# A change to a kernel

A Trainium2 kernel in raw Bass. Each change is traced through the code before it is run; then its result is given, and at the end why.

## The inputs

From the reference program:

~~~python
D_MODEL = 2048
BATCH = 1
SEQ = 256
DEPTH = 1
CHUNK = 64
SSM_EXPAND = 2
D_INNER = SSM_EXPAND * D_MODEL
SSM_HEAD_DIM = 64
SSM_HEADS = D_INNER // SSM_HEAD_DIM
SSM_GROUPS = 8
SSM_STATE = 128
CONV_K = 4
CONV_DIM = D_INNER + 2 * SSM_GROUPS * SSM_STATE
ATT_HEAD_DIM = 64
ATT_HEADS = D_MODEL // ATT_HEAD_DIM
ATT_KV_HEADS = 8
WINDOW = 128
WINDOW_CHUNKS = WINDOW // CHUNK
REL_BUCKETS = 32
REL_MAX_DIST = 128
D_FF = 4 * D_MODEL
EPS = 1e-6
Z_OFF = 0
XBC_OFF = Z_OFF + D_INNER
DT_OFF = XBC_OFF + CONV_DIM
Q_OFF = DT_OFF + SSM_HEADS
K_OFF = Q_OFF + ATT_HEADS * ATT_HEAD_DIM
V_OFF = K_OFF + ATT_KV_HEADS * ATT_HEAD_DIM
GA_OFF = V_OFF + ATT_KV_HEADS * ATT_HEAD_DIM
GB_OFF = GA_OFF + D_MODEL
IN_COLS = GB_OFF + D_MODEL
kernel_name = 'hybrid_ssd_swa_sink_encoder'
_drawn_inputs = setup_inputs
def setup_inputs(seed: int = 0) -> dict:
    key = jax.random.key(seed)
    ks = jax.random.split(key, 20)
    f32 = jnp.float32
    def nrm(k, shape, fan_in):
        return jax.random.normal(k, shape, f32) * (fan_in ** -0.5)
    x = jax.random.normal(ks[0], (BATCH, SEQ, D_MODEL), f32)
    rel_table = jax.random.normal(ks[1], (REL_BUCKETS, ATT_HEADS), f32) * 0.5
    norm1_w = 1.0 + 0.05 * jax.random.normal(ks[2], (DEPTH, D_MODEL), f32)
    w_in = nrm(ks[3], (DEPTH, D_MODEL, IN_COLS), D_MODEL)
    conv_w = nrm(ks[4], (DEPTH, CONV_K, CONV_DIM), CONV_K)
    conv_b = 0.02 * jax.random.normal(ks[5], (DEPTH, CONV_DIM), f32)
    dt0 = jnp.exp(jax.random.uniform(ks[6], (DEPTH, SSM_HEADS), f32,
                                     math.log(1e-3), math.log(1e-1)))
    dt_bias = dt0 + jnp.log(-jnp.expm1(-dt0))
    a_log = jnp.log(jax.random.uniform(ks[7], (DEPTH, SSM_HEADS), f32, 1.0, 16.0))
    d_skip = 1.0 + 0.05 * jax.random.normal(ks[8], (DEPTH, SSM_HEADS), f32)
    ssm_norm_w = 1.0 + 0.05 * jax.random.normal(ks[9], (DEPTH, D_INNER), f32)
    sinks = 0.5 * jax.random.normal(ks[10], (DEPTH, ATT_HEADS), f32)
    w_proj_ssm = nrm(ks[11], (DEPTH, D_INNER, D_MODEL), D_INNER)
    w_proj_attn = nrm(ks[12], (DEPTH, ATT_HEADS * ATT_HEAD_DIM, D_MODEL), ATT_HEADS * ATT_HEAD_DIM)
    w_out = nrm(ks[13], (DEPTH, D_MODEL, D_MODEL), D_MODEL)
    norm2_w = 1.0 + 0.05 * jax.random.normal(ks[14], (DEPTH, D_MODEL), f32)
    w_up = nrm(ks[15], (DEPTH, D_MODEL, D_FF), D_MODEL)
    w_down = nrm(ks[16], (DEPTH, D_FF, D_MODEL), D_FF)
    final_norm_w = 1.0 + 0.05 * jax.random.normal(ks[17], (D_MODEL,), f32)
    return {'x': x, 'rel_table': rel_table, 'norm1_w': norm1_w, 'w_in': w_in,
            'conv_w': conv_w, 'conv_b': conv_b, 'dt_bias': dt_bias, 'a_log': a_log,
            'd_skip': d_skip, 'ssm_norm_w': ssm_norm_w, 'sinks': sinks,
            'w_proj_ssm': w_proj_ssm, 'w_proj_attn': w_proj_attn, 'w_out': w_out,
            'norm2_w': norm2_w, 'w_up': w_up, 'w_down': w_down,
            'final_norm_w': final_norm_w}
def setup_inputs(seed=0):
    import zlib
    import numpy as np
    out = dict(_drawn_inputs(seed))
    spreads = {}
    factors = {'conv_b': 4.045, 'd_skip': 9.565, 'sinks': 8.0}
    for name, (base, spread) in spreads.items():
        noise = np.random.default_rng([zlib.crc32(name.encode()), seed]).standard_normal(out[name].shape)
        drawn = base * np.exp(spread * noise) if base else spread * noise
        out[name] = jnp.asarray(drawn.astype(out[name].dtype))
    for name, factor in factors.items():
        out[name] = (out[name] * factor).astype(out[name].dtype)
    return out
~~~

## The kernel

This version passes the check below. Parts that the changes do not touch are left out, as marked.

~~~python
from contextlib import ExitStack
import numpy as np
import concourse.bass as bass
from concourse import mybir
F32 = mybir.dt.float32
F32R = mybir.dt.float32r
ALU = mybir.AluOpType
ACT = mybir.ActivationFunctionType
AX = mybir.AxisListType
P = 128
T = 256
TB = T // P
D = 2048
DI = 4096
L = 64
NCH = T // L
SSM_H, SSM_G, NST = 64, 8, 128
HPG = SSM_H // SSM_G
# ... lines 19 to 34 left out
KT = D // P
KPU = 2
UPC = KT // KPU
# ... lines 38 to 42 left out
C_CONVB = C_CONVW + 4 * CONV_T
# ... lines 44 to 46 left out
C_SKIP = C_SSMN + DI // P
C_SINK = C_SKIP + DI // P
C_DTB = C_SINK + ATT_H
C_ALOG = C_DTB + 1
C_ALL = C_ALOG + 1
K_ID = 0
K_MASK = K_ID + P
SW = 3 * P
# ... lines 55 to 57 left out
class Lin:
# ... lines 59 to 67 left out
    def times(self, m):
        return Lin(self.c * m, [(k * m, r) for k, r in self.terms])
# ... lines 70 to 72 left out
    def val(self):
        v = self.c
        for k, r in self.terms:
            v = r * k + v
        return v
def at(base, step, i):
    return Lin(base + step * i) if isinstance(i, int) else Lin(base).along(step, i)
def cut_at_off(i, size, off):
    return slice(off + i * size, off + (i + 1) * size) if isinstance(i, int) else bass.ds(i * size + off, size)
def cut_at(i, size):
    return slice(i * size, (i + 1) * size) if isinstance(i, int) else bass.ds(i * size, size)
class Chunk:
    def __init__(self, unit, units, number):
        self.unit = unit
# ... lines 87 to 99 left out
U_MLP = U_OUT + 4 * UPC
HALF_U = 8 * UPC + 4 * 2 * UPC
# ... lines 102 to 107 left out
def x_chunk(g):
    return Chunk(at(U_X, 2 * UPC, g), UPC, at(N_X, 2, g))
def z_chunk(g):
    return Chunk(at(U_X + UPC, 2 * UPC, g), UPC, at(N_X + 1, 2, g))
# ... lines 112 to 127 left out
def up_chunk(half, j, pair=None):
    unit = Lin(U_MLP + j * UPC).along(HALF_U, half)
    number = Lin(N_MLP + j).along(HALF_N, half)
    if pair is not None:
        unit, number = unit.along(2 * UPC, pair), number.along(2, pair)
# ... lines 133 to 135 left out
def build(nc, x, w_in, w_ssm, w_att, w_out, w_up, w_down, rel_table, fnorm, cols_in, consts_in, onehot_in, out):
    decay_rows = nc.dram_tensor("decay_rows", (2, SSM_H, SW), F32).ap()
    bias_skew = nc.dram_tensor("bias_skew", (ATT_H, L, LINE), F32).ap()
    ctx = ExitStack()
    with ctx:
        def sb(name, shape, dt=F32, stack=ctx):
            return stack.enter_context(nc.sbuf_tensor(name, shape, dt))
        def sem(name):
            return ctx.enter_context(nc.semaphore(name))
# ... lines 145 to 149 left out
        cols = sb("cols", [P, C_ALL])
# ... lines 151 to 153 left out
        mask = consts[:, K_MASK:K_MASK + SW]
        ones = consts[:, K_ONES:K_ONES + P]
        mix = ExitStack()
        y32 = sb("y32", [P, 32, T], stack=mix)
        qatt = sb("qatt", [P, KT, T], stack=mix)
        kdup = sb("kdup", [P, KV, L + T], stack=mix)
        v_win = sb("v_win", [P, NCH, CW], stack=mix)
        bias_g = sb("bias_g", [P, 4, WIN], stack=mix)
        cbm = sb("cbm", [P, SSM_G, SW], stack=mix)
        dec = [sb(f"dec{n}", [P, 4, SW], stack=mix) for n in range(2)]
        xraw = sb("xraw", [P, 4, 3 + T], stack=mix)
        xc = sb("xc", [P, 4, T], stack=mix)
        x_fm = sb("x_fm", [P, 4, T], stack=mix)
        xdt = sb("xdt", [P, TB, CW], stack=mix)
        probs = sb("probs", [P, TB, CW], stack=mix)
        probsT = sb("probsT", [P, TB, CW], stack=mix)
        tmcols = sb("tmcols", [P, 4, SSM_H], stack=mix)
# ... lines 171 to 177 stand in the diff
        bc = y32[:, 0:16, :]
        dtw = y32[0:SSM_H, 16:32, :]
        line_sb = y32[0:ATT_H, 31, 0:LINE]
        relt_sb = y32[0:BUCKETS, 30, 0:ATT_H]
        onehot_sb = y32[0:BUCKETS, 30, ATT_H:ATT_H + LINE]
        zs = xc
        sq = xdt[:, :, :].rearrange("p b (j t) -> p (b j) t", t=T)
        ms_g, rstd_g = sq[:, 2, :], sq[:, 3, :]
        mrg = ExitStack()
        y_lo = sb("y_lo", [P, 32, T], F32R, stack=mrg)
        att_lo = sb("att_lo", [P, KT, T], F32R, stack=mrg)
        sga = sb("sga", [P, TB, CW], stack=mrg)
        sgb = sb("sgb", [P, TB, CW], stack=mrg)
        y_hi = sb("y_hi", [P, 32, T], F32R, stack=mrg)
        att_hi = sb("att_hi", [P, KT, T], F32R, stack=mrg)
        merged = sb("merged", [P, TB, D], stack=mrg)
        mrg.close()
        mlp = ExitStack()
        h_tm = sb("h_tm", [P, TB, D], stack=mlp)
        u2 = sb("u2", [P, TB, D], stack=mlp)
        relu = sb("relu", [P, 4, T], stack=mlp)
        relu2 = sb("relu2", [P, 4, T], stack=mlp)
        fw = sb("fw", [P, D], stack=mlp)
        hT_hi = sb("hT_hi", [P, 32, T], F32R, stack=mlp)
        hT_lo = sb("hT_lo", [P, 32, T], F32R, stack=mlp)
        mlp.close()
        acc = [ctx.enter_context(nc.psum_tensor(f"acc{n}", [P, 2, 512], F32)) for n in range(2)]
        mp = ctx.enter_context(nc.psum_tensor("mp", [P, 4, 512], F32))
        loaded = [sem(f"loaded{n}") for n in range(RING)]
        hi_ready, lo_ready, unit_used = sem("hi_ready"), sem("lo_ready"), sem("unit_used")
        chunk_free = [sem(f"chunk_free{n}") for n in range(2)]
        x_loaded, small_loaded = sem("x_loaded"), sem("small_loaded")
        table_loaded = sem("table_loaded")
        ss_ready, stat_step, rstd_ready, xn_ready = sem("ss_ready"), sem("stat_step"), sem("rstd_ready"), sem("xn_ready")
        ln_ready, ln_step = sem("ln_ready"), sem("ln_step")
        tr_done, st_hi_done, st_lo_done = sem("tr_done"), sem("st_hi_done"), sem("st_lo_done")
        dt_step, dt_act, dt_ready = sem("dt_step"), sem("dt_act"), sem("dt_ready")
        dtT_done, tmcols_ready, rows_stored = sem("dtT_done"), sem("tmcols_ready"), sem("rows_stored")
        line_done, line_copied, skew_stored = sem("line_done"), sem("line_copied"), sem("skew_stored")
        pads_ready, kv_copied, kv_spread = sem("pads_ready"), sem("kv_copied"), sem("kv_spread")
# ... lines 218 to 232 stand in the diff
        relu_done, relu_sq, hT_hi_done, hT_lo_done = sem("relu_done"), sem("relu_sq"), sem("hT_hi_done"), sem("hT_lo_done")
        out_ready, stored = sem("out_ready"), sem("stored")
        def spread(ap, *dims):
            return bass.AP(ap.tensor, ap.offset, [list(ap.ap[0])] + [list(d) for d in dims])
        block = ctx.enter_context(nc.Block())
        @block.sync
        def _(sp):
            sp.dma_start(x_tm[:, 0, :], x[0:P, :]).then_inc(x_loaded, 16)
            sp.dma_start(x_tm[:, 1, :], x[P:T, :]).then_inc(x_loaded, 16)
            sp.dma_start(cols[:, :], cols_in).then_inc(small_loaded, 16)
            sp.dma_start(consts[:, :], consts_in).then_inc(small_loaded, 16)
            def unit(n, src):
# ... lines 245 to 248 left out
            def chunk(ch, w, col, row0=0):
                for u in range(ch.units):
# ... lines 251 to 253 left out
                    unit(ch.unit + u, src.rearrange("(k p) c -> p k c", p=P))
            for u in range(DT_UNITS):
                unit(Lin(u), w_in[u * (D // 2):(u + 1) * (D // 2), DT_OFF:DT_OFF + P].rearrange("(k p) c -> p k c", p=P))
# ... lines 257 to 262 left out
            chunk(x_chunk(0), w_in, XBC_OFF)
            with sp.Fori(0, SSM_G - 1) as g:
                chunk(z_chunk(g), w_in, g * CW + Z_OFF)
                chunk(next_x(g), w_in, g * CW + (XBC_OFF + CW))
            chunk(z_chunk(SSM_G - 1), w_in, Z_OFF + (SSM_G - 1) * CW)
# ... lines 268 to 284 left out
            for b in range(TB):
                sp.wait_ge(out_ready, b + 1)
                sp.dma_start(out[b * P:(b + 1) * P, :], u2[:, b, :]).then_inc(stored, 16)
            sp.wait_ge(stored, 16 * TB)
        @block.gpsimd
        def _(pool):
            pool.memset(kdup[:, :, 0:L], 0.0).then_inc(pads_ready, 1)
            pool.memset(v_win[0:L, 0, :], 0.0).then_inc(pads_ready, 1)
            pool.memset(xraw[:, :, 0:3], 0.0).then_inc(pads_ready, 1)
            def group_qkv(g):
                pool.tensor_copy(q_g[:, :, :], qatt[:, cut_at(g, 2), :]).then_inc(qkv_ready, 1)
                pool.tensor_copy(k_g[:, :], kdup[:, cut_at(g, 1), :].rearrange("p a t -> p (a t)")).then_inc(qkv_ready, 1)
# ... lines 297 to 310 stand in the diff
                pool.tensor_tensor(sq[:, 0, :], sq[:, 0, :], sq[:, 1, :], ALU.add).then_inc(folded, 1)
# ... lines 312 to 318 stand in the diff
                group_qkv(g + 1)
            group(SSM_G - 1)
        @block.scalar
        def _(act):
            def cut(n, count, hooks=None):
                for u in range(count):
                    for hook in (hooks or {}).get(u, ()):
                        hook()
                    m = n + u
                    slot = m.mod(RING)
                    act.wait_ge(loaded[slot], (m.over(RING) + 1).times(16).val())
                    if m.c >= RING:
                        act.wait_ge(unit_used, (m + (1 - RING)).val())
                    act.activation(w_hi[:, slot, :], raw[:, slot, :], ACT.Copy).then_inc(hi_ready, 1)
            def wait_full(ch):
                act.wait_ge(unit_used, ch.end.val())
            def cut_chunk(ch, hooks=None):
                cut(ch.unit, ch.units, hooks)
            def statistics(r, src):
                for b in range(TB):
# ... lines 339 to 341 left out
                act.activation(stat[:, 4:6], stat[:, 2:4], ACT.Ln).then_inc(ln_step, 1)
                act.wait_ge(ln_step, r + 1)
                act.activation(stat[:, 6:8], stat[:, 4:6], ACT.Exp, scale=-0.5).then_inc(ln_ready, 1)
            def u2_like(r):
                return (y32[:, 16:32, :].rearrange("p (b j) t -> p b (j t)", b=TB), u2, u2)[r]
            def stationary(r, wcol):
                for kp in range(KT // 2):
                    act.wait_ge(tr_done, 8 * r + kp + 1)
                    for j in range(2):
                        k = 2 * kp + j
                        src = mp[:, kp % 4, j * T:(j + 1) * T]
                        scale = 1.0 if wcol is None else cols[:, wcol + k:wcol + k + 1]
                        ins = act.activation(st_hi[:, k, :], src, ACT.Copy, scale=scale)
                        ins.then_inc(st_hi_done, 1)
# ... lines 356 to 362 left out
            def bias_line():
                act.wait_ge(line_done, 1)
                act.activation(line_sb, mp[0:ATT_H, 3, 0:LINE], ACT.Copy).then_inc(line_copied, 1)
# ... lines 366 to 368 left out
            def dt_bias():
                act.wait_ge(unit_used, DT_UNITS)
                act.activation(dtw[:, 0, :], mp[0:SSM_H, 0, 0:T], ACT.Identity,
                               bias=cols[0:SSM_H, C_DTB:C_DTB + 1]).then_inc(dt_act, 1)
                act.activation(smx[0:SSM_H, 0, 0:1], cols[0:SSM_H, C_ALOG:C_ALOG + 1], ACT.Exp).then_inc(dt_act, 1)
            def dt_exp():
                act.wait_ge(dt_step, 2)
                act.activation(dtw[:, 2, :], dtw[:, 1, :], ACT.Exp).then_inc(dt_act, 1)
            def dt_ln():
                act.wait_ge(dt_step, 3)
                act.activation(dtw[:, 4, :], dtw[:, 3, :], ACT.Ln).then_inc(dt_act, 1)
            def store_rows():
                act.wait_ge(dt_ready, 1)
                rows = dtw[:, 10:13, :].rearrange("h a t -> h (a t)")
                for half in range(2):
                    act.dma_start(decay_rows[half], rows[:, half * SW:(half + 1) * SW]).then_inc(rows_stored, 16)
            def load_decays(g):
                for n in range(2):
                    for half in range(2):
# ... lines 388 to 390 left out
                        act.dma_start(dec[n][half * L:(half + 1) * L, :, :], src).then_inc(dec_loaded, 16)
# ... lines 392 to 414 left out
            def queries_out(j):
                ch = q_chunk(j)
                wait_full(ch)
                act.activation(qatt[:, 4 * j:4 * j + 4, :], banks(ch), ACT.Copy, scale=HD ** -0.5).then_inc(chunk_free[ch.bank], 1)
            def conv_in(ch):
                wait_full(ch)
                act.activation(xraw[:, :, 3:3 + T], banks(ch), ACT.Copy).then_inc(chunk_free[ch.bank], 1)
            def conv_silu(k, dst):
                act.wait_ge(conv_done, (k + 1).val())
                act.activation(dst, xc[:, :, :], ACT.Silu).then_inc(silu_done, 1)
# ... lines 425 to 427 left out
            for j in range(1, 4):
                cut_chunk(bc_chunk(j), {3: [lambda: conv_in(bc_chunk(j - 1))],
                                        6: [lambda: conv_silu(Lin(j - 1), bc[:, 4 * (j - 1):4 * j, :])]})
            cut_chunk(q_chunk(0), {3: [lambda: conv_in(bc_chunk(3))], 6: [lambda: conv_silu(Lin(3), bc[:, 12:16, :])]})
            for j in range(1, 4):
                cut_chunk(q_chunk(j), {3: [lambda: queries_out(j - 1)]})
            def first_loads():
                act.wait_ge(rows_stored, 32)
                load_decays(0)
                act.wait_ge(skew_stored, 16)
                load_bias(0)
            cut_chunk(x_chunk(0), {3: [lambda: queries_out(3)], 4: [first_loads]})
            def mixers(g, last):
# ... lines 441 to 448 stand in the diff
                    act.activation(probs[:, :, :], probs[:, :, :], ACT.Exp).then_inc(exped, 1)
                def probsT_out():
                    act.wait_ge(pT_done, (it + 1).val())
                    act.activation(probsT[:, :, :], mp[:, 0:2, :], ACT.Copy).then_inc(pT_copied, 1)
                def z_silu():
                    wait_full(z)
                    act.activation(zs[:, :, :], banks(z), ACT.Silu).then_inc(chunk_free[1], 1)
                def square():
                    act.wait_ge(gated, (it + 1).val())
                    act.activation(sq, y32[:, cut_at(g, 4), :], ACT.Square).then_inc(squared, 1)
                def att_out():
                    act.wait_ge(pv_done, (it + 1).val())
                    act.activation(qatt[:, cut_at(g, 2), :], mp[:, 0, :].rearrange("p (j t) -> p j t", j=2),
# ... lines 462 to 470 stand in the diff
                def next_decays():
# ... lines 472 to 482 stand in the diff
            mixers(SSM_G - 1, True)
            def gate(ch, dst):
                wait_full(ch)
                act.activation(dst, acc[ch.bank][:, :, :], ACT.Sigmoid).then_inc(chunk_free[ch.bank], 1)
            def cut_y(part):
                if part == 0:
                    act.wait_ge(y_out, 4 * SSM_G)
                if part < 8:
                    dst, src = y_hi[:, cut_at(part, 4), :], y32[:, cut_at(part, 4), :]
                else:
                    dst, src = att_hi[:, cut_at(part - 8, 4), :], qatt[:, cut_at(part - 8, 4), :]
                act.activation(dst, src, ACT.Copy).then_inc(y_hi_done, 1)
            cut_chunk(gb_chunk(0), {3: [lambda: gate(ga_chunk(0), sga[:, :, :])] + [lambda p=p: cut_y(p) for p in range(0, 4)],
                                    5: [lambda p=p: cut_y(p) for p in range(4, 8)],
                                    7: [lambda p=p: cut_y(p) for p in range(8, 12)]})
            def merge_gates(j, last):
                cut_chunk(ssm_chunk(j), {3: [lambda: gate(gb_chunk(j), sgb[:, :, :])]})
                cut_chunk(att_chunk(j))
                if not last:
                    cut_chunk(next_ga(j))
                    def gate_a():
                        act.wait_ge(chunk_free[0], ssm_chunk(j).left.val())
                        gate(next_ga(j), sga[:, :, :])
                    def sgb_used():
                        act.wait_ge(mg_done, at(2, 2, j).val())
# ... lines 508 to 511 left out
            cut(out_chunk(0).unit, RING)
            act.wait_ge(mg_done, 8)
            for b in range(TB):
# ... lines 515 to 523 left out
            def up_hooks(half, j, pair=None):
# ... lines 525 to 530 left out
                def relu_():
                    wait_full(ch)
                    act.activation(relu[:, :, :], banks(ch), ACT.Relu).then_inc(chunk_free[ch.bank], 1)
# ... lines 534 to 554 left out
        def _(dve):
            def cut(n, count, hooks=None):
                for u in range(count):
                    for hook in (hooks or {}).get(u, ()):
                        hook()
                    m = n + u
                    slot = m.mod(RING)
                    dve.wait_ge(hi_ready, (m + 1).val())
                    dve.tensor_tensor(w_lo[:, slot, :], raw[:, slot, :], w_hi[:, slot, :], ALU.subtract).then_inc(lo_ready, 1)
# ... lines 564 to 567 left out
            def statistics(r, src, dst):
                dve.wait_ge(ss_ready, 2 * (r + 1))
                dve.tensor_scalar(stat[:, 2:4], stat[:, 0:2], 1.0 / D, EPS, ALU.mult, ALU.add).then_inc(stat_step, 1)
                dve.wait_ge(ln_ready, r + 1)
                y0, ms, t = stat[:, 6:8], stat[:, 2:4], stat[:, 8:10]
                dve.tensor_tensor(t, y0, y0, ALU.mult).then_inc(stat_step, 1)
                dve.wait_ge(stat_step, 4 * r + 2)
                dve.tensor_tensor(t, t, ms, ALU.mult).then_inc(stat_step, 1)
                dve.wait_ge(stat_step, 4 * r + 3)
                dve.tensor_scalar(t, t, -0.5, 1.5, ALU.mult, ALU.add).then_inc(stat_step, 1)
                dve.wait_ge(stat_step, 4 * r + 4)
                dve.tensor_tensor(stat[:, 10:12], y0, t, ALU.mult).then_inc(rstd_ready, 1)
                dve.wait_ge(rstd_ready, r + 1)
                if dst is not None:
                    for b in range(TB):
                        dve.tensor_scalar(dst[:, b, :], src[:, b, :], stat[:, 10 + b:11 + b], None, ALU.mult).then_inc(xn_ready, 1)
            def stationary(r, wcol):
                for kp in range(KT // 2):
                    for j in range(2):
# ... lines 587 to 589 left out
                        scale = 1.0 if wcol is None else cols[:, wcol + k:wcol + k + 1]
                        dve.scalar_tensor_tensor(st_lo[:, k, :], src, scale, st_hi[:, k, :],
                                                 ALU.mult, ALU.subtract).then_inc(st_lo_done, 1)
# ... lines 593 to 596 left out
            def step(ins, s, count):
                ins.then_inc(s, 1)
# ... lines 599 to 618 left out
            def cumulate():
# ... lines 620 to 631 left out
                s01, s12, s012 = smx[0:SSM_H, 2, 0:1], smx[0:SSM_H, 2, 1:2], smx[0:SSM_H, 2, 2:3]
# ... lines 633 to 639 left out
                lower, upper = rows[:, 0:SW].rearrange("h (c l) -> h c l", l=L), rows[:, SW:2 * SW].rearrange("h (c l) -> h c l", l=L)
                def put(dst, c, add, last=False):
                    if c is None:
                        ins = dve.memset(dst, 0.0)
                    elif add is None:
                        ins = dve.tensor_copy(dst, acs[:, c, :])
                    else:
                        ins = dve.tensor_scalar(dst, acs[:, c, :], add, None, ALU.add)
                    ins.then_inc(dt_ready if last else dt_step, 1)
                for k, (c, add) in enumerate([(0, None), (1, tot[0]), (2, s01), (3, s012), (2, None), (3, tot[2])]):
                    put(lower[:, k, :], c, add)
                for k, (c, add) in enumerate([(None, None), (1, None), (2, tot[1]), (3, s12), (None, None), (3, None)]):
# ... lines 652 to 658 stand in the diff
            def conv(k, tile0, ch):
                def half(t0):
                    def run():
                        if t0 == 0:
                            dve.wait_ge(chunk_free[ch.bank], ch.left.val())
                        base = k.times(15) + (4 * t0)
                        for tap in range(4):
                            for t in (t0, t0 + 1):
                                src = xraw[:, t, tap:tap + T]
                                wt = tile0 * 4 + (4 * t + C_CONVW + tap)
                                wcol = cols[:, cut_at(wt, 1)]
                                if tap == 0:
                                    ins = dve.tensor_scalar(xc[:, t, :], src, wcol, cols[:, cut_at(tile0 + (t + C_CONVB), 1)],
                                                            ALU.mult, ALU.add)
                                else:
                                    dve.wait_ge(conv_step, (base + (2 * (tap - 1) + (t - t0) + 1)).val())
                                    ins = dve.scalar_tensor_tensor(xc[:, t, :], src, wcol, xc[:, t, :], ALU.mult, ALU.add)
                                ins.then_inc(conv_done if (tap, t) == (3, 3) else conv_step, 1)
# ... lines 677 to 683 left out
            def mask_cb(g):
                dve.wait_ge(cb_done, g + 1)
                dve.tensor_tensor(cbm[:, g, :], mp[:, g % 4, 0:SW], mask, ALU.mult).then_inc(cbm_ready, 1)
            cut_chunk(q_chunk(1), {5: [lambda: mask_cb(0), lambda: mask_cb(1)], 6: [lambda: mask_cb(2), lambda: mask_cb(3)]})
            cut_chunk(q_chunk(2), {3: [lambda: mask_cb(4), lambda: mask_cb(5)], 4: [lambda: mask_cb(6), lambda: mask_cb(7)]})
            cut_chunk(q_chunk(3))
            cut_chunk(x_chunk(0))
# ... lines 691 to 707 stand in the diff
                    for e in range(2):
                        be = spread(bias_g[:, e, :], (0, TB), (2 * WIN, 2), (1, WIN))
                        ins = dve.tensor_tensor(probs[:, e, :].rearrange("p (b t k) -> p b t k", b=TB, t=2),
                                                mp[:, e, :].rearrange("p (b t k) -> p b t k", b=TB, t=2), be, ALU.add)
                    ins.then_inc(sm_step, 1)
                    dve.wait_ge(sm_step, (sm + 1).val())
                    dve.memset(probs[0:L, :, 0:2 * WIN].rearrange("p e (t k) -> p e t k", t=2)[:, :, :, 0:L], MASKED).then_inc(sm_step, 1)
# ... lines 715 to 723 stand in the diff
                def softmax_norm():
                    dve.wait_ge(exped, (it.times(2) + 2).val())
                    dve.tensor_reduce(den, pr, AX.X, ALU.add).then_inc(sm_step, 1)
                    dve.wait_ge(sm_step, (sm + 5).val())
                    dve.tensor_tensor(den, den, less, ALU.add).then_inc(sm_step, 1)
                    dve.wait_ge(sm_step, (sm + 6).val())
                    dve.reciprocal(rec, den).then_inc(sm_step, 1)
                    dve.wait_ge(sm_step, (sm + 7).val())
                    dve.tensor_tensor(pr, pr, spread(rec, (1, 8), (0, WIN)), ALU.mult).then_inc(probs_ready, 1)
                def times_dt():
                    dve.wait_ge(xT_done, (it + 1).val())
                    for blk in range(TB):
                        dts = spread(tmcols[:, blk, cut_at(g, HPG)], (1, HPG), (0, HD))
                        dve.tensor_tensor(xdt[:, blk, :].rearrange("p (h d) -> p h d", d=HD),
                                          mp[:, 2 + blk, :].rearrange("p (h d) -> p h d", d=HD), dts, ALU.mult).then_inc(xdt_ready, 1)
                yg = y32[:, cut_at(g, 4), :]
                def add_skip():
                    dve.wait_ge(y_done, (it + 1).val())
                    dve.wait_ge(silu_done, (it + 5).val())
                    for t in range(4):
                        src = mp[:, 2 + t // 2, (t % 2) * T:(t % 2 + 1) * T]
                        dve.scalar_tensor_tensor(yg[:, t, :], x_fm[:, t, :], cols[:, cut_at(g * 4 + (C_SKIP + t), 1)], src,
                                                 ALU.mult, ALU.add).then_inc(gate_step, 1)
                def gate():
                    dve.wait_ge(chunk_free[1], z.left.val())
                    dve.wait_ge(gate_step, at(4, 4, g).val())
                    dve.tensor_tensor(yg, yg, zs[:, :, :], ALU.mult).then_inc(gated, 1)
                def mean_square():
# ... lines 752 to 774 stand in the diff
            mixers(SSM_G - 1)
            def cut_y(part):
                dve.wait_ge(y_hi_done, part + 1)
                lo, full, hi, s = (y_lo, y32, y_hi, cut_at(part, 4)) if part < 8 else (att_lo, qatt, att_hi, cut_at(part - 8, 4))
                dve.tensor_tensor(lo[:, s, :], full[:, s, :], hi[:, s, :], ALU.subtract).then_inc(y_lo_done, 1)
            cut_chunk(gb_chunk(0), {4: [lambda p=p: cut_y(p) for p in range(0, 4)],
# ... lines 781 to 783 left out
            def merge(j, last):
                ssm, att = ssm_chunk(j), att_chunk(j)
                def mcols(b):
                    return merged[:, b, cut_at(j, CW)]
                def ssm_part():
                    wait_full(ssm)
                    dve.wait_ge(chunk_free[0], ssm.turn.val())
                    for b in range(TB):
                        dve.tensor_tensor(mcols(b), acc[0][:, b, :], sga[:, b, :], ALU.mult).then_inc(mg_step if b == 0 else chunk_free[0], 1)
                def att_part():
                    wait_full(att)
                    dve.wait_ge(chunk_free[1], att.turn.val())
                    for b in range(TB):
                        dve.tensor_tensor(sgb[:, b, :], acc[1][:, b, :], sgb[:, b, :], ALU.mult).then_inc(mg_step if b == 0 else chunk_free[1], 1)
                    dve.wait_ge(chunk_free[0], ssm.left.val())
                    dve.wait_ge(chunk_free[1], att.left.val())
                    for b in range(TB):
# ... lines 801 to 826 left out
            def cut_h(half, j, pair=None):
# ... lines 828 to 832 left out
                def run():
                    dve.wait_ge(hT_hi_done, (q + 1).val())
                    dve.tensor_tensor(hT_lo[:, tiles, :], relu2[:, :, :], hT_hi[:, tiles, :], ALU.subtract).then_inc(hT_lo_done, 1)
# ... lines 836 to 848 left out
            for b in range(TB):
                dve.scalar_tensor_tensor(u2[:, b, :], h_tm[:, b, :], stat[:, 10 + b:11 + b], fw[:, :],
                                         ALU.mult, ALU.mult).then_inc(out_ready, 1)
        @block.tensor
        def _(pe):
# ... lines 854 to 875 left out
            def feature_major(ch, hooks=None):
                start_chunk(ch)
                for u in range(ch.units):
                    for hook in (hooks or {}).get(u, ()):
                        hook()
                    m = ch.unit + u
                    slot = m.mod(RING)
                    pe.wait_ge(lo_ready, (m + 1).val())
                    for kk in range(KPU):
                        k = u * KPU + kk
                        for t in range(4):
                            ws = slice(kk * CW + t * P, kk * CW + (t + 1) * P)
                            o = acc[ch.bank][:, t // 2, (t % 2) * T:(t % 2 + 1) * T]
                            pe.matmul(o, w_hi[:, slot, ws], st_hi[:, k, :], start=(k == 0 and t % 2 == 0), stop=False, skip_group_check=True)
                            pe.matmul(o, w_hi[:, slot, ws], st_lo[:, k, :], start=False, stop=False, skip_group_check=True)
                            mm = pe.matmul(o, w_lo[:, slot, ws], st_hi[:, k, :], start=False, stop=(k == KT - 1), skip_group_check=True)
                    mm.then_inc(unit_used, 1)
            def transposes(r, src):
                for kp in range(KT // 2):
                    if kp >= 4:
                        pe.wait_ge(st_lo_done, KT * r + 2 * (kp - 3))
                    for j in range(2):
                        for b in range(TB):
                            k = 2 * kp + j
                            mm = pe.transpose(mp[:, kp % 4, j * T + b * P:j * T + (b + 1) * P], src[:, b, k * P:(k + 1) * P], ident)
# ... lines 901 to 905 left out
            for u in range(DT_UNITS):
                pe.wait_ge(lo_ready, u + 1)
                for kk in range(UE // P):
                    k = u * (UE // P) + kk
                    ws = slice(kk * P, (kk + 1) * P)
                    o = mp[:, 0, 0:T]
# ... lines 912 to 916 left out
            pe.matmul(mp[0:ATT_H, 3, 0:LINE], relt_sb, onehot_sb, start=True, stop=True).then_inc(line_done, 1)
            feature_major(K_CHUNK)
            def dt_transposes():
                pe.wait_ge(dt_ready, 1)
                for n, tile in enumerate((8, 9)):
                    for blk in range(TB):
                        mm = pe.transpose(mp[:, 2, (2 * n + blk) * SSM_H:(2 * n + blk + 1) * SSM_H],
                                          dtw[:, tile, blk * P:(blk + 1) * P], ident[0:SSM_H, 0:SSM_H])
                mm.then_inc(dtT_done, 1)
            token_major(V_CHUNK, st_hi, st_lo)
            feature_major(bc_chunk(0), {3: [dt_transposes]})
            for j in range(1, 4):
                feature_major(bc_chunk(j))
            feature_major(q_chunk(0))
# ... lines 931 to 937 stand in the diff
                            pe.wait_ge(cbm_ready, g - 3)
                        b_, c_ = bc[:, g, :], bc[:, SSM_G + g, :]
                        pe.matmul(mp[:, g % 4, 0:T], b_[:, 0:P], c_, start=True, stop=True)
                        pe.matmul(mp[:, g % 4, T:SW], b_[:, P:T], c_[:, P:T], start=True, stop=True).then_inc(cb_done, 1)
                return [run]
            feature_major(q_chunk(1), {1: cb_products(range(4)), 6: cb_products(range(4, 8))})
            feature_major(q_chunk(2))
            feature_major(q_chunk(3))
            feature_major(x_chunk(0))
            pe.wait_ge(cbm_ready, SSM_G)
            def mixers(g, last):
                it = at(0, 1, g)
                def scores_ready():
                    pe.wait_ge(qkv_ready, at(3, 3, g).val())
                def scores():
                    for b in range(TB):
                        for h in range(4):
                            ps = slice((h % 2) * HD, (h % 2 + 1) * HD)
                            for e in range(2):
                                c = 2 * b + e
                                at_ = (2 * b + h // 2) * WIN
                                mm = pe.matmul(mp[e * L:(e + 1) * L, h % 2, at_:at_ + WIN],
                                               q_g[ps, h // 2, c * L:(c + 1) * L], k_g[ps, c * L:c * L + WIN], start=True, stop=True)
                    mm.then_inc(scores_done, 1)
                def x_transposes():
                    pe.wait_ge(silu_done, (it + 5).val())
                    for blk in range(TB):
                        for t in range(4):
                            mm = pe.transpose(mp[:, 2 + blk, t * P:(t + 1) * P], x_fm[:, t, blk * P:(blk + 1) * P], ident)
                    mm.then_inc(xT_done, 1)
                def p_transposes():
                    pe.wait_ge(probs_ready, (it + 1).val())
                    for b in range(TB):
                        for h in range(4):
                            hs = slice(h * WIN, (h + 1) * WIN)
                            mm = pe.transpose(mp[:, b, hs], probs[:, b, hs], ident)
                    mm.then_inc(pT_done, 1)
                def ssd():
                    pe.wait_ge(xdt_ready, at(2, 2, g).val())
                    pe.wait_ge(mix_ready, at(2, 2, g).val())
                    for h in range(HPG):
                        t, hp = h // 2, slice((h % 2) * HD, (h % 2 + 1) * HD)
                        hs = slice(h * HD, (h + 1) * HD)
                        d = dec[h // 4][:, h % 4, :]
                        o = mp[hp, 2 + t // 2, (t % 2) * T:(t % 2 + 1) * T]
                        pe.matmul(o, xdt[:, 0, hs], d[:, 0:T], start=True, stop=False)
                        mm = pe.matmul(o[:, P:T], xdt[:, 1, hs], d[:, T:SW], start=False, stop=True)
                    mm.then_inc(y_done, 1)
                def weighted_values():
                    pe.wait_ge(pT_copied, (it + 1).val())
                    for c in range(NCH):
                        for e in range(2):
                            o = mp[e * HD:(e + 1) * HD, 0, :].rearrange("p (t q) -> p t q", t=2)[:, :, c * L:(c + 1) * L]
                            pt = probsT[:, e, :].rearrange("p (b t q) -> p b t q", b=2, t=2)[:, c // 2, :, (c % 2) * L:(c % 2 + 1) * L]
                            mm = pe.matmul(o, v_g[:, c, :], pt, start=True, stop=True)
                    mm.then_inc(pv_done, 1)
# ... lines 994 to 1001 stand in the diff
                    feature_major(next_x(g), hooks)
                pe.wait_ge(att_copied, (it + 1).val())
                pe.wait_ge(ms_ready, (it + 1).val())
            with pe.Fori(0, SSM_G - 1) as g:
                mixers(g, False)
            mixers(SSM_G - 1, True)
# ... lines 1008 to 1024 left out
            with pe.Fori(0, 2) as half:
                with pe.Fori(0, 4) as pair:
                    for j in range(2):
                        feature_major(up_chunk(half, j, pair))
                def all_h():
                    pe.wait_ge(hT_lo_done, at(8, 8, half).val())
                pe.wait_ge(hT_lo_done, at(7, 8, half).val())
# ... lines 1032 to 1041 left out
def kernel(x, rel_table, norm1_w, w_in, conv_w, conv_b, dt_bias, a_log, d_skip, ssm_norm_w, sinks,
# ... lines 1043 to 1052 left out
    cols = np.concatenate([
# ... lines 1054 to 1078 left out
~~~

## The check

Each version is built for the chip and then run in the instruction-level simulator with its race detector on. The run must end, and the outputs must be finite and agree with the reference within bounds. A version can fail by a data race, a semaphore race, a deadlock, NaN or inf, wrong values, a read of memory that it has not written, or a refusal by the build. The simulator fills memory that was never written with NaN and refuses most reads of bytes that still belong to an earlier tile. The race detector takes semaphore waits and drains, with what follows from them, as order. Queue order serves between TensorE's matmuls and transposes, except in the row-tile case below; on another engine it does not order a compute instruction's write after an earlier compute instruction's read, whatever the distance. It also counts as data races, when nothing orders them, two engines on one PSUM bank and 32-partition quadrant, reads included; two matmuls from different row tiles of one tiling mode into one bank and quadrant; and two Pool instructions in which different Q7 cores both read or both write the same 16 partitions, the cores being counted from each operand's start partition. A wait on an engine's compute instruction covers its earlier compute instructions. Most reads of SBUF or PSUM bytes last written under another tensor's name are refused, padding included.

## Change 1, to the kernel above

~~~diff
--- before.py
+++ after.py
@@ -171,7 +171,6 @@
         q_g = sb("q_g", [P, 2, T], stack=mix)
         k_g = sb("k_g", [P, L + T], stack=mix)
         v_g = sb("v_g", [P, NCH, HD], stack=mix)
-        cb_g = sb("cb_g", [P, SW], stack=mix)
         smx = sb("smx", [P, 5, 8], stack=mix)
         mix.close()
         x_tm = y32[:, 0:16, :].rearrange("p (b j) t -> p b (j t)", b=TB)
@@ -218,15 +217,15 @@
         q_copied = sem("q_copied")
         xraw_ready, conv_step, conv_done, silu_done = sem("xraw_ready"), sem("conv_step"), sem("conv_done"), sem("silu_done")
         cb_done, cbm_ready = sem("cb_done"), sem("cbm_ready")
-        dec_loaded, clamped, dec_exp, mix_ready = sem("dec_loaded"), sem("clamped"), sem("dec_exp"), sem("mix_ready")
+        dec_loaded, dec_exp, mix_ready = sem("dec_loaded"), sem("dec_exp"), sem("mix_ready")
         bias_loaded = sem("bias_loaded")
         scores_done, sm_step, shifted, exped = sem("scores_done"), sem("sm_step"), sem("shifted"), sem("exped")
         probs_ready, pT_done, pT_copied = sem("probs_ready"), sem("pT_done"), sem("pT_copied")
         pv_done, att_copied = sem("pv_done"), sem("att_copied")
         xT_done, xdt_ready, y_done, z_ready = sem("xT_done"), sem("xdt_ready"), sem("y_done"), sem("z_ready")
         gate_step, gated, squared, sumsq_done = sem("gate_step"), sem("gated"), sem("squared"), sem("sumsq_done")
-        cb_step, fold_step, folded = sem("cb_step"), sem("fold_step"), sem("folded")
-        gn_step, ms_ready, gn_ln, rstd0_ready, y_out = sem("gn_step"), sem("ms_ready"), sem("gn_ln"), sem("rstd0_ready"), sem("y_out")
+        fold_step, folded = sem("fold_step"), sem("folded")
+        gn_step, ms_ready, root_g_ready, y_out = sem("gn_step"), sem("ms_ready"), sem("root_g_ready"), sem("y_out")
         y_hi_done, y_lo_done = sem("y_hi_done"), sem("y_lo_done")
         qkv_ready, mg_step, mg_done = sem("qkv_ready"), sem("mg_step"), sem("mg_done")
         h_loaded, h_step, fw_loaded = sem("h_loaded"), sem("h_step"), sem("fw_loaded")
@@ -297,14 +296,6 @@
                 pool.tensor_copy(v_g[:, :, :], v_win[:, :, cut_at(g, HD)]).then_inc(qkv_ready, 1)
             def group(g):
                 it = at(0, 1, g)
-                pool.wait_ge(dec_exp, (it.times(2) + 1).val())
-                pool.tensor_copy(cb_g[:, :], cbm[:, cut_at(g, 1), :].rearrange("p a t -> p (a t)")).then_inc(cb_step, 1)
-                pool.wait_ge(cb_step, (it + 1).val())
-                cb = spread(cb_g[:, :], (0, 4), (1, SW))
-                for k in range(2):
-                    if k == 1:
-                        pool.wait_ge(dec_exp, (it.times(2) + 2).val())
-                    pool.tensor_tensor(dec[k][:, :, :], dec[k][:, :, :], cb, ALU.mult).then_inc(mix_ready, 1)
                 pool.wait_ge(squared, (it + 1).val())
                 pool.tensor_tensor(sq[:, 0:2, :], sq[:, 0:2, :], sq[:, 2:4, :], ALU.add).then_inc(fold_step, 1)
                 pool.wait_ge(fold_step, (it + 1).val())
@@ -312,7 +303,6 @@
             pool.wait_ge(chunk_free[1], q_chunk(3).left.val())
             pool.wait_ge(kv_spread, 64)
             group_qkv(0)
-            pool.wait_ge(cbm_ready, SSM_G)
             with pool.Fori(0, SSM_G - 1) as g:
                 group(g)
                 pool.wait_ge(pv_done, g + 1)
@@ -441,8 +431,13 @@
                 it = at(0, 1, g)
                 z = z_chunk(g)
                 def decay_exp(k):
-                    act.wait_ge(clamped, (it.times(2) + (k + 1)).val())
-                    act.activation(dec[k][:, :, :], dec[k][:, :, :], ACT.Exp).then_inc(dec_exp, 1)
+                    act.wait_ge(dec_loaded, at(64, 64, g).val())
+                    for h in range(4):
+                        for blk in range(TB):
+                            minus_s = tmcols[:, 2 + blk, cut_at(g * HPG + (4 * k + h), 1)]
+                            lo, hi = (0, T) if blk == 0 else (T, SW)
+                            ins = act.activation(dec[k][:, h, lo:hi], dec[k][:, h, lo:hi], ACT.Exp, bias=minus_s)
+                    ins.then_inc(dec_exp, 1)
                 def softmax_exp():
                     act.wait_ge(shifted, (it.times(2) + 2).val())
                     act.activation(smx[:, 1, :], smx[:, 1, :], ACT.Exp).then_inc(exped, 1)
@@ -462,9 +457,7 @@
                                    ACT.Copy).then_inc(att_copied, 1)
                 def group_rstd():
                     act.wait_ge(ms_ready, (it + 1).val())
-                    act.activation(rstd_g, ms_g, ACT.Ln).then_inc(gn_ln, 1)
-                    act.wait_ge(gn_ln, (it + 1).val())
-                    act.activation(rstd_g, rstd_g, ACT.Exp, scale=-0.5).then_inc(rstd0_ready, 1)
+                    act.activation(rstd_g, ms_g, ACT.Sqrt).then_inc(root_g_ready, 1)
                 def next_bias():
                     act.wait_ge(shifted, (it.times(2) + 2).val())
                     load_bias(g + 1)
@@ -472,11 +465,11 @@
                     act.wait_ge(y_done, (it + 1).val())
                     load_decays(g + 1)
                 hooks = {1: [lambda: decay_exp(0)], 2: [lambda: decay_exp(1)], 3: [lambda: conv_in(x_chunk(g))],
-                         6: [lambda: conv_silu(it + 4, x_fm[:, :, :])], 7: [softmax_exp],
-                         10: [probsT_out], 11: [z_silu], 13: [square, att_out], 15: [group_rstd]}
+                         6: [lambda: conv_silu(it + 4, x_fm[:, :, :])], 8: [softmax_exp],
+                         11: [probsT_out], 12: [z_silu], 13: [square], 14: [att_out], 15: [group_rstd]}
                 if not last:
-                    hooks[8] = [next_bias]
-                    hooks[12] = [next_decays]
+                    hooks[9] = [next_bias]
+                    hooks[13] = [next_decays, square]
                 cut(z.unit, 2 * UPC, hooks)
             with act.Fori(0, SSM_G - 1) as g:
                 mixers(g, False)
@@ -652,7 +645,9 @@
                     put(upper[:, k, :], c, add, last=(k == 5))
             def dt_columns():
                 dve.wait_ge(dtT_done, 1)
-                dve.tensor_copy(tmcols[:, :, :], mp[:, 2, 0:4 * SSM_H].rearrange("p (a h) -> p a h", a=4)).then_inc(tmcols_ready, 1)
+                both = mp[:, 2, 0:4 * SSM_H].rearrange("p (a h) -> p a h", a=4)
+                dve.tensor_copy(tmcols[:, 0:2, :], both[:, 0:2, :]).then_inc(tmcols_ready, 1)
+                dve.tensor_scalar(tmcols[:, 2:4, :], both[:, 2:4, :], -1.0, None, ALU.mult).then_inc(tmcols_ready, 1)
             cut_chunk(K_CHUNK, {5: [dt_a], 7: [dt_b]})
             cut_chunk(V_CHUNK, {2: [dt_c], 4: [cumulate]})
             cut_chunk(bc_chunk(0), {6: [dt_columns]})
@@ -691,17 +686,15 @@
             def mixers(g):
                 it = at(0, 1, g)
                 z = z_chunk(g)
-                def clamp(k):
-                    dve.wait_ge(dec_loaded, at(64, 64, g).val())
-                    for h in range(4):
-                        for blk in range(TB):
-                            s = tmcols[:, 2 + blk, cut_at(g * HPG + (4 * k + h), 1)]
-                            lo, hi = (0, T) if blk == 0 else (T, SW)
-                            ins = dve.tensor_scalar(dec[k][:, h, lo:hi], dec[k][:, h, lo:hi], s, 0.0, ALU.subtract, ALU.min)
-                    ins.then_inc(clamped, 1)
+                def decay_mix(k):
+                    dve.wait_ge(dec_exp, (it.times(2) + (k + 1)).val())
+                    cb = spread(cbm[:, cut_at(g, 1), :], (0, 4), (1, SW))
+                    dve.scalar_tensor_tensor(dec[k][:, :, :], dec[k][:, :, :], 1.0, cb, ALU.min, ALU.mult).then_inc(mix_ready, 1)
                 sm = it.times(7)
                 pr = probs[:, :, :].rearrange("p b (h k) -> p (b h) k", k=WIN)
                 mx, less, den, rec = (smx[:, n, :] for n in range(4))
+                sk = spread(cols[:, cut_at_off(g, 4, C_SINK)], (1, 2), (0, TB), (2, 2))
+                mx2 = mx.rearrange("p (e b t) -> p e b t", e=2, b=TB)
                 def softmax_max():
                     dve.wait_ge(scores_done, (it + 1).val())
                     dve.wait_ge(bias_loaded, at(32, 32, g).val())
@@ -715,9 +708,8 @@
                     dve.wait_ge(sm_step, (sm + 2).val())
                     dve.tensor_reduce(mx, pr, AX.X, ALU.max).then_inc(sm_step, 1)
                     dve.wait_ge(sm_step, (sm + 3).val())
-                    sk = spread(cols[:, cut_at_off(g, 4, C_SINK)], (1, 2), (0, TB), (2, 2))
-                    mx2 = mx.rearrange("p (e b t) -> p e b t", e=2, b=TB)
                     dve.tensor_tensor(mx2, mx2, sk, ALU.max).then_inc(sm_step, 1)
+                def softmax_shift():
                     dve.wait_ge(sm_step, (sm + 4).val())
                     dve.tensor_tensor(less.rearrange("p (e b t) -> p e b t", e=2, b=TB), sk, mx2, ALU.subtract).then_inc(shifted, 1)
                     dve.tensor_tensor(pr, pr, spread(mx, (1, 8), (0, WIN)), ALU.subtract).then_inc(shifted, 1)
@@ -752,23 +744,25 @@
                     dve.wait_ge(sumsq_done, (it + 1).val())
                     dve.tensor_scalar(ms_g, mp[:, 1, 0:T], 1.0 / (4 * P), EPS, ALU.mult, ALU.add).then_inc(ms_ready, 1)
                 def normalise():
-                    gn = it.times(4)
-                    dve.wait_ge(rstd0_ready, (it + 1).val())
+                    gn = it.times(5)
                     y0, ms, t_ = rstd_g, ms_g, sq[:, 0, :]
+                    dve.wait_ge(root_g_ready, (it + 1).val())
+                    dve.reciprocal(y0, y0).then_inc(gn_step, 1)
+                    dve.wait_ge(gn_step, (gn + 1).val())
                     dve.tensor_tensor(t_, y0, y0, ALU.mult).then_inc(gn_step, 1)
-                    dve.wait_ge(gn_step, (gn + 1).val())
+                    dve.wait_ge(gn_step, (gn + 2).val())
                     dve.tensor_tensor(t_, t_, ms, ALU.mult).then_inc(gn_step, 1)
-                    dve.wait_ge(gn_step, (gn + 2).val())
+                    dve.wait_ge(gn_step, (gn + 3).val())
                     dve.tensor_scalar(t_, t_, -0.5, 1.5, ALU.mult, ALU.add).then_inc(gn_step, 1)
-                    dve.wait_ge(gn_step, (gn + 3).val())
+                    dve.wait_ge(gn_step, (gn + 4).val())
                     dve.tensor_tensor(t_, y0, t_, ALU.mult).then_inc(gn_step, 1)
-                    dve.wait_ge(gn_step, (gn + 4).val())
+                    dve.wait_ge(gn_step, (gn + 5).val())
                     for t in range(4):
                         dve.scalar_tensor_tensor(yg[:, t, :], yg[:, t, :], cols[:, cut_at(g * 4 + (C_SSMN + t), 1)], t_,
                                                  ALU.mult, ALU.mult).then_inc(y_out, 1)
                 a, b = conv(it + 4, g * 4, x_chunk(g))
-                cut(z.unit, 2 * UPC, {0: [lambda: clamp(0)], 1: [lambda: clamp(1)], 4: a, 5: b, 6: [softmax_max],
-                                      8: [softmax_norm], 9: [times_dt], 11: [add_skip], 12: [gate], 15: [mean_square]})
+                cut(z.unit, 2 * UPC, {2: [lambda: decay_mix(0)], 3: [lambda: decay_mix(1)], 4: a, 5: b, 6: [softmax_max], 7: [softmax_shift],
+                                      8: [times_dt], 9: [softmax_norm], 12: [add_skip], 13: [gate], 15: [mean_square]})
                 normalise()
             with dve.Fori(0, SSM_G - 1) as g:
                 mixers(g)
@@ -931,7 +925,7 @@
             def cb_products(groups):
                 def run():
                     pe.wait_ge(silu_done, 4)
-                    pe.wait_ge(tmcols_ready, 1)
+                    pe.wait_ge(tmcols_ready, 2)
                     pe.wait_ge(line_copied, 1)
                     for g in groups:
                         if g >= 4:
@@ -994,8 +988,8 @@
                 def sums_of_squares():
                     pe.wait_ge(folded, (it + 1).val())
                     pe.matmul(mp[:, 1, 0:T], ones, sq[:, 0, :], start=True, stop=True).then_inc(sumsq_done, 1)
-                feature_major(z_chunk(g), {0: [scores_ready], 1: [scores], 4: [x_transposes], 6: [p_transposes], 7: [ssd]})
-                hooks = {1: [weighted_values], 4: [sums_of_squares]}
+                feature_major(z_chunk(g), {0: [scores_ready], 1: [scores], 4: [x_transposes], 7: [p_transposes]})
+                hooks = {0: [ssd], 2: [weighted_values], 4: [sums_of_squares]}
                 if last:
                     token_major(ga_chunk(0), st_hi, st_lo, hooks)
                 else:
~~~

### Trace

1. The hunks, in order.
   - `cb_g` is dropped, so later mix tensors move down by 1536 bytes per partition.
   - Semaphores `clamped`, `cb_step`, `gn_ln` and `rstd0_ready` go; `root_g_ready` comes.
   - Pool loses the copy of `cbm` and the two products into `dec[k]`, with their waits.
   - ScalarE `decay_exp` waits on `dec_loaded` and runs eight Exps with bias `minus_s` from `tmcols` rows 2 and 3.
   - `group_rstd` becomes one Sqrt; ScalarE hooks move.
   - `dt_columns` negates `tmcols[:, 2:4, :]` and increments `tmcols_ready` twice.
   - VectorE `clamp` becomes `decay_mix`; `softmax_shift` is split off; `normalise` gains a reciprocal; hooks move.
   - TensorE waits for `tmcols_ready` 2; `p_transposes` moves to unit 7, `ssd` to unit 8, `weighted_values` to unit 10.

2. `tmcols`. `dt_transposes` writes tiles 8 and 9 into four column blocks, so rows 0 and 1 serve `times_dt` (dt) and rows 2 and 3 are the cumulative sums. Their only printed reader was `clamp`, which subtracted them; the bias now adds their negative, so the sign is right. Does ScalarE read them after the write? `cb_products` waits for 2 in `q_chunk(1)`, and ScalarE's later waits on `unit_used` follow those matmuls. Both VectorE instructions read PSUM bank 2 before that wait is met, and each has one PSUM input. Closed.

3. `dec[k]` order. Four DMAs of 16 make 64 per group: ScalarE waits for 64 at g=0, 256 at g=3, 512 at g=7. `decay_exp(0)` and `(1)` raise `dec_exp` to 1 and 2 at g=0, to 15 and 16 at g=7, and `decay_mix(k)` waits for `2*it + k + 1`. Each mix increments `mix_ready` once, so `ssd` waits for 2, 8, 16. The next loads wait for `y_done`, after TensorE's reads. Every slice 0:T and T:SW of the four heads is covered. Ordered.

4. `cbm` is now read on its own writer's engine. Is that read ordered? For g=0 `decay_mix` waits on `dec_exp`, issued by ScalarE after `unit_used` waits that follow `cb_products(range(4, 8))`, where TensorE had waited on `cbm_ready` up to 4. Group 0's entry is covered. Later groups follow units that TensorE runs after `pe.wait_ge(cbm_ready, SSM_G)`. The stepped view `spread(cbm[...], (0, 4), (1, SW))` has shape [128, 4, 384], equal to `dec[k]`. Operands are legal.

5. Could the moved hooks deadlock? TensorE stops before unit 7 for `probs_ready`, with seven units of the group used. VectorE gives it at hook 9, needing units 7 and 8 cut by ScalarE and `exped` from ScalarE hook 8. Unit 8 needs `unit_used` of base + 9 - RING, which holds for a ring of two or more; a ring of one could not run ahead even for the old hooks. `times_dt` at hook 8 needs `xT_done`, given at TensorE unit 4. Then `ssd` before unit 8 has its counts. `weighted_values` before unit 10 needs `pT_copied` from ScalarE hook 11, whose unit 10 needs base + 11 - RING while TensorE has given base + 10. `next_decays` at 13 needs `y_done`, from unit 8. `square` at 13 needs `gated`, from VectorE hook 13, needing only unit 12. `sums_of_squares` before unit 12 needs `folded`, after `square`; ScalarE cuts unit 12 with base + 13 - RING. `att_out` at 14 and `group_rstd` at 15 follow. No cycle. In the non-last case `hooks[13]` is replaced by a list that includes `square`, so none is lost.

6. PSUM banks. Scores are in banks 0 and 1 until `softmax_max` has read them; `p_transposes` waits for `probs_ready`. `x_transposes` fill 2 and 3; `ssd` waits for `xdt_ready`. `weighted_values` rewrites bank 0 after `pT_copied`; the sums rewrite bank 1 later. `att_out` reads bank 0 while `mean_square` reads bank 1. The next scores wait on `att_copied` and `ms_ready`. No shared bank and quadrant is unordered.

7. Aliases `xdt`/`sq` and `xc`/`zs`. `square` overwrites `xdt` after `gated`, which follows `y_done`. `z_silu` overwrites `xc` after TensorE finished z, which follows `x_transposes` and its `silu_done` wait. The next `times_dt` waits on `xT_done`, hence `conv_done`, which covers VectorE's earlier `normalise`. Ordered.

8. `normalise`. Five increments per group: gn+1 reciprocal, +2, +3, +4, +5, each waited before the dependent read. `ACT.Sqrt` writes `rstd_g` after `ms_ready`, which follows Pool's fold through `folded` and `sumsq_done`. The Newton step repairs Sqrt's error. The Trainium skill recommends exactly reciprocal on VectorE with Sqrt on ScalarE. Closed.

9. Pool. With its products gone, `squared` gates the fold and `pv_done` gates `group_qkv(g + 1)`, after the scores and value reads. Closed. `softmax_shift` still waits for sm+4 and `next_bias` for `shifted`.

10. Range of the Exp. Formerly `ALU.subtract, ALU.min` with 0.0 kept its argument at or below zero. Now the raw difference goes in, and `ALU.min` with 1.0 comes afterwards. Is the difference positive anywhere? Row t minus column s is positive for t before s, since the sums fall. `put(upper[:, k, :], None, ...)` puts 0.0 for chunk 0 against sources in chunk 1, so there the argument is minus the local sum of up to 64 steps.

11. Its size. `a_log` gives rates from 1 to 16, and `dt_bias` inverts softplus at 1e-3 to 1e-1. The dt projection of normalised rows has spread near 1, so mean dt is about 1.5 times that base. For base 0.08 and rate 14 a chunk sums to about 64 * 0.12 * 14 = 108, beyond fp32's exponential limit of about 88.7. The product of base and rate must exceed roughly 0.8 to 0.9; under the two draws that is some 3 to 4 percent of heads, so two or three of 64 heads are expected. An overflow to inf in `dec` is therefore likely, though the seed decides.

12. Does it reach an output? `(inf min 1.0) * cb` is 1.0 times a masked zero, which is 0, so no NaN follows and output values would agree. The inf nevertheless is written by ScalarE and stands in SBUF until `decay_mix`. The check names NaN or inf as a failure, and a value on the way counts if the simulator tests intermediate writes. Whether it does is the one open point.

13. Weighing. Orders, counts, banks and operands close. The only exposed place is `act.activation(dec[k][:, h, lo:hi], ..., ACT.Exp, bias=minus_s)` without its clamp: an infinity is likely there from the first group that holds a fast-decaying head. If only outputs are tested, the later minimum hides it and the version passes. The forecast leans to a stop on the non-finite intermediate.

Verdict before the run: it produces NaN or inf (chance of passing: 42 in 100).

### Result

The version produced NaN or inf.

~~~text
NonfiniteError: dt.float32@dec0_set+640:[[1536, 128], [1, 128]]_acted has 66 nonfinite elements, 0.40283203125%
~~~

## Trying a fix

Steps 10 to 12 found this fault. Offset 640 is 384 + 256, so head 1 of `dec[0]`, columns T:SW; 66 of 128 * 128 Exp results overflowed. The argument must be clamped before Exp. Relu of `s` minus row does so on ScalarE, sparing VectorE the old pass.

~~~diff
--- before.py
+++ after.py
@@ -218,5 +218,5 @@
         xraw_ready, conv_step, conv_done, silu_done = sem("xraw_ready"), sem("conv_step"), sem("conv_done"), sem("silu_done")
         cb_done, cbm_ready = sem("cb_done"), sem("cbm_ready")
-        dec_loaded, dec_exp, mix_ready = sem("dec_loaded"), sem("dec_exp"), sem("mix_ready")
+        dec_loaded, clamped, dec_exp, mix_ready = sem("dec_loaded"), sem("clamped"), sem("dec_exp"), sem("mix_ready")
         bias_loaded = sem("bias_loaded")
         scores_done, sm_step, shifted, exped = sem("scores_done"), sem("sm_step"), sem("shifted"), sem("exped")
@@ -435,8 +435,10 @@
                     for h in range(4):
                         for blk in range(TB):
-                            minus_s = tmcols[:, 2 + blk, cut_at(g * HPG + (4 * k + h), 1)]
+                            s = tmcols[:, 2 + blk, cut_at(g * HPG + (4 * k + h), 1)]
                             lo, hi = (0, T) if blk == 0 else (T, SW)
-                            ins = act.activation(dec[k][:, h, lo:hi], dec[k][:, h, lo:hi], ACT.Exp, bias=minus_s)
-                    ins.then_inc(dec_exp, 1)
+                            ins = act.activation(dec[k][:, h, lo:hi], dec[k][:, h, lo:hi], ACT.Relu, bias=s, scale=-1.0)
+                    ins.then_inc(clamped, 1)
+                    act.wait_ge(clamped, (it.times(2) + (k + 1)).val())
+                    act.activation(dec[k][:, :, :], dec[k][:, :, :], ACT.Exp, scale=-1.0).then_inc(dec_exp, 1)
                 def softmax_exp():
                     act.wait_ge(shifted, (it.times(2) + 2).val())
@@ -646,7 +648,5 @@
             def dt_columns():
                 dve.wait_ge(dtT_done, 1)
-                both = mp[:, 2, 0:4 * SSM_H].rearrange("p (a h) -> p a h", a=4)
-                dve.tensor_copy(tmcols[:, 0:2, :], both[:, 0:2, :]).then_inc(tmcols_ready, 1)
-                dve.tensor_scalar(tmcols[:, 2:4, :], both[:, 2:4, :], -1.0, None, ALU.mult).then_inc(tmcols_ready, 1)
+                dve.tensor_copy(tmcols[:, :, :], mp[:, 2, 0:4 * SSM_H].rearrange("p (a h) -> p a h", a=4)).then_inc(tmcols_ready, 1)
             cut_chunk(K_CHUNK, {5: [dt_a], 7: [dt_b]})
             cut_chunk(V_CHUNK, {2: [dt_c], 4: [cumulate]})
@@ -926,5 +926,5 @@
                 def run():
                     pe.wait_ge(silu_done, 4)
-                    pe.wait_ge(tmcols_ready, 2)
+                    pe.wait_ge(tmcols_ready, 1)
                     pe.wait_ge(line_copied, 1)
                     for g in groups:
~~~

Relu gives max(s - row, 0), and Exp with scale -1.0 gives exp(min(row - s, 0)), at most about 1, with live entries unchanged. `clamped` rises by one per call, giving 1 and 2 for g = 0 and 15 and 16 for g = 7, and orders Relu before Exp. `tmcols` is no longer negated and is ready with one increment. The new self-wait cannot close a cycle. The main remaining risk is a fault in the moved hooks or the rewritten `normalise` that the early stop hid. Chance of passing: 83 in 100.

The patched version passed the check.

The run confirms that clamping before the Exp keeps every checked value finite and that the counts hold; it was not run on a chip. It really keeps the infinity from being written, but by the printed code the mixed values are the same apart from rounding, so what it mends is the objection of the check. It gives up the negated `tmcols` rows and the single ScalarE pass: each `dec[k]` now takes eight Relus, a wait and one Exp. `ALU.min` with 1.0 stays in `decay_mix`, where the bound already holds up to Exp's rounding.

## Why change 1 failed

The deciding rule comes from the message: a value on the way must be finite, not the outputs alone. Before the change, `ALU.subtract, ALU.min` with 0.0 in `clamp` bounded the Exp's argument at every element, masked ones included.

On a chip, not run, `min(exp(d), 1)` equals `exp(min(d, 0))` by the code apart from rounding, so only the checker objects, provided the ALU's min handles inf normally.

The trace in hindsight. Steps 10 and 11 decided it: the lost clamp, the zero stored in `upper`, and a sum beyond Exp's limit. Step 12's open point, whether an intermediate counts, is settled by the message. Step 10 cites chunk 0 against sources in chunk 1; the columns reported belong to chunks 2 and 3, where the fifth `put` of `upper` stores the same zero.

The word "exactly" in step 8 goes too far, though both instructions are the ones named: the Trainium skill gives VectorE's reciprocal followed by a Sqrt ACTIVATE, while the code does Sqrt first and the reciprocal after.

Step 11's 3 to 4 percent recounts to about 3.2 to 4.5, two or three heads, but it rests on an assumed dt spread and mean. Step 12's masked zero rests on the mask contents, which are not printed. The patched version's pass bears out the orders and counts of the moved hooks that the early stop had left untested.

To carry over. When a clamp is moved from before an Exp to after it, bound the raw argument over every element, masked ones included: the final value may be unchanged while the Exp itself overflows, and this check rejects that.
